# A change to a kernel

A Trainium2 kernel in raw Bass. Each change is traced through the code before it is run; then its result is given, and at the end why.

## The inputs

From the reference program:

~~~python
D_MODEL = 1024
BATCH = 1
SEQ = 512
DEPTH = 2
NORM_EPS = 1e-6
ROPE_BASE = 10000.0
RW_HEADS = 4
RW_HEAD_DIM = 64
RW_DIM = RW_HEADS * RW_HEAD_DIM
RW_DECAY_RANK = 32
RW_A_RANK = 32
RW_V_RANK = 32
RW_GATE_RANK = 64
RW_GN_EPS = 64e-5
RW_IN = 3 * RW_DIM + RW_DECAY_RANK + RW_A_RANK + RW_GATE_RANK
RET_HEADS = 4
RET_HEAD_DIM = 64
RET_DIM = RET_HEADS * RET_HEAD_DIM
RET_CHUNK = 128
RET_IN = 4 * RET_DIM
MLA_HEADS = 8
MLA_NOPE = 64
MLA_ROPE = 32
MLA_V = 64
MLA_Q_RANK = 384
MLA_KV_RANK = 256
MLA_DIM = MLA_HEADS * MLA_V
MLA_IN = MLA_Q_RANK + MLA_KV_RANK + MLA_ROPE
ATTN_BLOCK = 128
IN_DIM = RW_IN + RET_IN + MLA_IN
MIX_DIM = RW_DIM + RET_DIM + MLA_DIM
D_FF = -(-(8 * D_MODEL) // (3 * 256)) * 256
N_EVEN = (DEPTH + 1) // 2
N_ODD = DEPTH // 2
RG_WIDTH = D_MODEL
RG_HEADS = 8
RG_HEAD_DIM = RG_WIDTH // RG_HEADS
RG_CONV = 4
RG_C = 8.0
RG_CONV_LEFT = 2
SC_WIDTH = D_MODEL
SC_CONV = 3
SC_CONV_LEFT = 1
EVEN_IN = 2 * RG_WIDTH + 4 * SC_WIDTH
GLA_HEADS = 4
def setup_inputs(seed=0):
    out = dict(first_inputs(seed))
    for name, value in second_inputs(seed + 1).items():
        if name != "x":
            out[name + "_2"] = value
    return out
def setup_inputs(seed=0):
    import zlib
    import numpy as np
    out = dict(_drawn_inputs(seed))
    spreads = {}
    factors = {'rw_gn_b': 3.125,
     'rw_v0': 28.192,
     'mla_q_norm': 3.71,
     'rg_gate_b_2': 8.0,
     'rw_v1': 6.404,
     'rw_v2': 6.641}
    for name, (base, spread) in spreads.items():
        noise = np.random.default_rng([zlib.crc32(name.encode()), seed]).standard_normal(out[name].shape)
        drawn = base * np.exp(spread * noise) if base else spread * noise
        out[name] = jnp.asarray(drawn.astype(out[name].dtype))
    for name, factor in factors.items():
        out[name] = (out[name] * factor).astype(out[name].dtype)
    return out
~~~

## The kernel

This version passes the check below. Parts that the changes do not touch are left out, as marked.

~~~python
from contextlib import ExitStack
import numpy as np
import concourse.bass as bass
from concourse import mybir
ALU = mybir.AluOpType
ACT = mybir.ActivationFunctionType
F32 = mybir.dt.float32
F32R = mybir.dt.float32r
I32 = mybir.dt.int32
AX_X = mybir.AxisListType.X
P = 128
D = 1024
T = 512
NT = T // P
DT = D // P
DEPTH = 2
EPS = 1e-6
RW_H, RW_HD = 4, 64
RW_DIM = RW_H * RW_HD
# ... lines 20 to 22 left out
RW_CHUNK = 64
NC = T // RW_CHUNK
HALF_E = float(np.exp(-0.5))
RET_H = 4
MLA_H, MLA_NOPE, MLA_ROPE, MLA_V = 8, 64, 32, 64
# ... lines 28 to 57 left out
def _con(name, n):
    CON[name] = (sum(c for _, c in CON.values()), n)
_con("ident", P)
_con("ones", P)
_con("inv_freq", 2)
FIRST_CON = 2 * P + 2
for _name in ("ones64", "rot_ret", "upper", "upper_strict", "lower", "lower_strict",
              "upper_pair", "lower_pair", "causal"):
# ... lines 66 to 71 stand in the diff
NCON = sum(c for _, c in CON.values())
def constants():
    c = np.zeros((P, NCON), np.float32)
    def put(name, a):
        o, n = CON[name]
        c[:, o:o + n] = a
    i = np.arange(P)
# ... lines 79 to 89 left out
    put("rot_ret", rot)
    rot = np.zeros((P, MLA_ROPE))
    for m in range(MLA_ROPE):
        if m < 16:
            rot[MLA_NOPE + m + 16, m] = -1.0
# ... lines 95 to 100 stand in the diff
    put("lower_strict", same & (row > col))
    put("upper_pair", (row // 2 == col // 2) & (row < col))
    put("lower_pair", (row // 2 == col // 2) & (row > col))
    for b in LEVELS:
        put(f"lower_off{b}", (row // (2 * b) == col // (2 * b)) & (row // b > col // b))
    put("causal", np.where(col <= row, 0.0, NEG))
    inv = np.stack([
# ... lines 108 to 165 left out
        return np.concatenate([cols(w, s, P) for s in starts], axis=1)
# ... lines 167 to 210 left out
    return np.concatenate([out[name].ravel() for name, _ in slab_plan()])
# ... lines 212 to 215 left out
    def put(name, v):
        o, n = PAR[name]
        a[:, o:o + n] = v.reshape(n, P).T
    for l in range(DEPTH):
        for name, src in (("attn_norm", "attn_norm"), ("mu", "rw_mu"), ("w0", "rw_w0"), ("a0", "rw_a0"),
                          ("k_k", "rw_k_k"), ("k_a", "rw_k_a"), ("r_k", "rw_r_k"), ("gn_w", "rw_gn_w"),
                          ("gn_b", "rw_gn_b"), ("q_norm", "mla_q_norm"), ("kv_norm", "mla_kv_norm"),
                          ("ffn_norm", "ffn_norm")):
# ... lines 224 to 256 left out
        self.sem, self.value = None, 0
    def up(self, sem):
        self.given[id(sem)] = self.given.get(id(sem), 0) + 1
        self.sem, self.value = sem, self.given[id(sem)]
        return sem
    def next(self, sem, n=1):
        self.seen[id(sem)] = self.seen.get(id(sem), 0) + n
        return self.seen[id(sem)]
def two_blocks(nc, x_in, pos_in, slabs_in, par_in, small_in, gates_in, con_in, out):
    with ExitStack() as ctx:
        def sb(name, shape, dt=F32):
            return ctx.enter_context(nc.sbuf_tensor(name, shape, dt))
        def sem(name):
            return ctx.enter_context(nc.semaphore(name))
# ... lines 271 to 281 left out
        con = sb("con", [P, NCON])
# ... lines 283 to 289 left out
        stat = sb("stat", [P, 4, MLA_H * NT])
# ... lines 291 to 294 left out
        decay_end = sb("decay_end", [P, 2, NC])
        gla_dec = sb("gla_dec", [P, 3, 2, NC])
        banks = [ctx.enter_context(nc.psum_tensor(f"bank{i}", [P, T], F32)) for i in range(BANKS)]
        def A(t, n=1):
            return arena[:, t:t + n, :]
        def R(t):
            return arena_split[:, t, :]
        def flat(t, n):
            return arena[:, t:t + n, :].rearrange("p a b -> p (a b)")
        def cst(name):
            o, n = CON[name]
            return con[:, o:o + n]
# ... lines 307 to 316 left out
        high_ready, parts_ready = sem("high_ready"), sem("parts_ready")
        slab_loaded = [sem(f"slab_loaded{i}") for i in range(SLOTS)]
        psum_ready, act_released, dve_released = sem("psum_ready"), sem("act_released"), sem("dve_released")
        act_done, dve_done, pool_done = sem("act_done"), sem("dve_done"), sem("pool_done")
# ... lines 321 to 352 left out
        values_ready = sem("values_ready")
        r_decayed, k_decayed, k_carried = sem("r_decayed"), sem("k_decayed"), sem("k_carried")
# ... lines 355 to 362 stand in the diff
        conv_padded = sem("conv_padded")
        conv_ready = sem("conv_ready")
# ... lines 365 to 379 left out
        plan = slab_plan()
        slab_index = {name: n for n, (name, _) in enumerate(plan)}
        split_slabs = [name for name, _ in plan if is_split(name)]
        split_index = {name: n for n, name in enumerate(split_slabs)}
        HN_HIGH, HN_LOW = 31, 39
# ... lines 385 to 391 stand in the diff
        book = {}
        order = []
# ... lines 394 to 411 left out
        def finished(key):
            return book[key][0] + 1
        def bank(key):
            return banks[book[key][0] % BANKS]
        def taken(key):
            _, who, count = book[key]
            return released[who], count
        block = ctx.enter_context(nc.Block())
        @block.tensor
        def _(pe):
            cnt = Count()
            def group(key, owner):
                n = len(order)
                if n >= BANKS:
                    _, who, count = book[order[n - BANKS]]
                    pe.wait_ge(released[who], count)
                owned[owner].append(key)
                book[key] = (n, owner, len(owned[owner]))
                order.append(key)
                return banks[n % BANKS]
# ... lines 432 to 517 left out
            def mla(l):
# ... lines 519 to 540 left out
                for u in range(len(units) + 3):
# ... lines 542 to 556 left out
                    if 0 <= u - 3 < len(units):
# ... lines 558 to 560 left out
                        if w == 0:
                            pe.wait_ge(*taken(("vt", l, NT - 1)))
# ... lines 563 to 579 left out
                        gemm(("vgate", l, hp), "act", rows, [small[0:32, V2 + hp * P:V2 + (hp + 1) * P]],
                             [A(2)[0:32, 0, :]])
            def retention(l):
# ... lines 583 to 606 stand in the diff
                    gemm(("rss", l, hp), "act", rows, [cst("ones64")], [A(41 + hp)[:, 0, :]])
            def rwkv(l):
                pe.wait_ge(bonus_product_ready, cnt.next(bonus_product_ready))
                for hp in range(2):
                    gemm(("bonus", l, hp), "dve", rows, [cst("ones64")], [A(37 + hp)[:, 0, :]])
                pe.wait_ge(scan_inputs_ready, cnt.next(scan_inputs_ready))
                pe.wait_ge(values_ready, cnt.next(values_ready))
                for n, src in enumerate((14, 33, 35, 27)):
                    if src == 27:
                        pe.wait_ge(k_carried, cnt.next(k_carried))
                    for hp in range(2):
                        b = group(("tok", l, n, hp), "act")
                        for j in range(NT):
                            mm = pe.transpose(b[:, j * P:(j + 1) * P], A(src + hp)[:, 0, j * P:(j + 1) * P],
# ... lines 621 to 641 stand in the diff
                    for n, b in enumerate(LEVELS):
                        pe.wait_ge(lower_off_ready, cnt.next(lower_off_ready))
                        for e in range(2):
                            if n:
                                pe.wait_ge(*taken(("Xt", l, hp, n - 1, e)))
                            else:
                                pe.wait_ge(inverse_ready, cnt.next(inverse_ready))
                            bk = group(("T1", l, hp, n, e), "act")
                            for j in range(NT):
                                js = slice(j * P, (j + 1) * P)
                                mm = pe.matmul(bk[:, js], Lo[:, e, js], Xt[:, e, js], start=(j == 0), stop=(j == 3))
                            mm.then_inc(psum_ready, 1)
                        for e in range(2):
# ... lines 655 to 657 left out
                            bk = group(("Xt", l, hp, n, e), "dve")
                            for j in range(NT):
                                js = slice(j * P, (j + 1) * P)
                                mm = pe.matmul(bk[:, js], X[:, e, js], T1[:, e, js], start=(j == 0), stop=(j == 3))
                            mm.then_inc(psum_ready, 1)
                            if n < len(LEVELS) - 1:
                                bk = group(("X", l, hp, n, e), "dve")
                                for j in range(NT):
                                    js = slice(j * P, (j + 1) * P)
                                    mm = pe.matmul(bk[:, js], T1[:, e, js], X[:, e, js], start=(j == 0), stop=(j == 3))
                                mm.then_inc(psum_ready, 1)
                    for e in range(2):
                        pe.wait_ge(*taken(("Xt", l, hp, len(LEVELS) - 1, e)))
                    bk = group(("MV", l, hp), "act")
                    pe.wait_ge(*taken(("tok", l, 0, 1)))
                    for j in range(NT):
                        for e in range(2):
                            js = slice(j * P, (j + 1) * P)
                            c0 = j * P + e * 64
# ... lines 677 to 688 stand in the diff
                    for j in range(NT):
                        for e in range(2):
                            js = slice(j * P, (j + 1) * P)
                            c0 = j * P + e * 64
                            mm = pe.matmul(bk[:, c0:c0 + 64], Xt[:, e, js], A(35 + hp)[:, 0, c0:c0 + 64],
# ... lines 694 to 744 stand in the diff
                for hp in range(2):
                    pe.wait_ge(y_squares_ready, cnt.next(y_squares_ready))
                    gemm(("yvar", l, hp), "act", rows, [cst("ones64")], [A(51 + hp)[:, 0, :]])
            pe.wait_ge(ones_loaded, 16)
            for l in range(DEPTH):
# ... lines 750 to 776 left out
                for m in range(DT // 2):
                    w = out_weights(m)
                    bk = group(("o", l, m), "dve")
# ... lines 780 to 797 left out
                            split_gemm(("up", l, 0), "dve", split_tiles(both, DT * P, DT), fn_parts, parts_step)
# ... lines 799 to 827 left out
            for m in range(2):
                w = split_tiles(split_slab(f"even_out{m}"), 0, 2 * DT)
                bk = group(("eo", m), "act")
# ... lines 831 to 883 left out
            def gla_scores(hd):
                pe.wait_ge(gla_inputs_ready, cnt.next(gla_inputs_ready))
                for d in range(2):
                    b = group(("gs", hd, d), "dve")
                    for j in range(NT):
                        js = slice(j * P, (j + 1) * P)
                        mm = pe.matmul(b[:, js], gla_t(hd, d, 2)[:, js], gla_t(hd, d, 1)[:, js], start=(j == 0), stop=(j == NT - 1))
                    mm.then_inc(psum_ready, 1)
                for d in range(2):
                    b = group(("gkt", hd, d), "act")
                    for j in range(NT):
                        js = slice(j * P, (j + 1) * P)
                        mm = pe.transpose(b[:, js], gla_t(hd, d, 0)[:, js], cst("ident"))
# ... lines 897 to 913 stand in the diff
                    pe.wait_ge(*taken(("gkv", hd, d, GLA_PARTS[-1])))
                for eh in range(2):
                    b = group(("go", hd, eh), "act")
                    for j in range(NT):
                        js = slice(j * P, (j + 1) * P)
                        pe.matmul(b[:, js], gv(j)[:, hd * 256 + eh * P:hd * 256 + (eh + 1) * P], A(GLA_PT + hd % 2)[:, 0, js],
# ... lines 920 to 942 left out
            for m in range(DT // 2):
                w = split_tiles(split_slab(f"odd_out{m // 2}"), (m % 2) * DT * P, DT)
                bk = group(("oo", m), "act")
# ... lines 946 to 960 left out
        def _(act):
            cnt = Count()
            f = act.activation
            def copy_out(key, dst, rows=slice(0, P), n=T, scale=1.0, func=ACT.Copy):
                act.wait_ge(psum_ready, finished(key))
                b = bank(key)
                f(dst, b[rows, 0:n], func, scale=scale).then_inc(cnt.up(act_released), 1)
# ... lines 968 to 994 left out
            for l in range(DEPTH):
# ... lines 996 to 1071 left out
                for hp in range(2):
                    ins = f(A(hp)[:, 0, :], A(12 + hp)[:, 0, :], ACT.Square, scale=pr(f"k_k{l}", hp))
# ... lines 1074 to 1087 left out
                if l:
                    for hp in range(2):
                        act.wait_ge(psum_ready, finished(("vgate", l, hp)))
                        b = bank(("vgate", l, hp))
                        f(A(hp)[:, 0, :], b[:, :], ACT.Sigmoid, bias=pr(f"v0{l}", hp)).then_inc(cnt.up(act_released), 1)
                for hp in range(2):
                    act.wait_ge(psum_ready, finished(("ry", l, hp)))
                    b = bank(("ry", l, hp))
                    f(A(39 + hp)[:, 0, :], b[:, :], ACT.Copy).then_inc(cnt.up(act_done), 1)
                    f(A(41 + hp)[:, 0, :], b[:, :], ACT.Square).then_inc(cnt.up(act_released), 1)
# ... lines 1098 to 1101 left out
                for n in range(4):
                    for hp in range(2):
                        dst = A((41, 43, 45, 47)[n], 2).rearrange("p a (j d) -> p (a j) d", d=RW_DIM)
                        act.wait_ge(psum_ready, finished(("tok", l, n, hp)))
                        b = bank(("tok", l, n, hp))
                        f(dst[:, :, hp * P:(hp + 1) * P], b[:, :].rearrange("p (j d) -> p j d", d=P),
                                     ACT.Copy).then_inc(cnt.up(act_released), 1)
                for hp in range(2):
                    for e in range(2):
                        copy_out(("L", l, hp, e), A(17 + e)[:, 0, :])
                    if hp == 0:
                        act.wait_ge(mix_ret_ready, cnt.next(mix_ret_ready))
                        for i in range(2):
                            copy_out(("z", l, 2, i), A(39 + i)[:, 0, :])
                    for n in range(len(LEVELS)):
# ... lines 1117 to 1133 stand in the diff
                    f(A(51 + hp)[:, 0, :], A(49 + hp)[:, 0, :], ACT.Square).then_inc(cnt.up(y_squares_ready), 1)
                for hp in range(2):
                    deviation(("yvar", l, hp), A(51 + hp)[:, 0, :], RW_HD, 1)
                act.wait_ge(mix_rw_ready, cnt.next(mix_rw_ready))
                for k in MIX_ORDER[6:8]:
                    high(MIX_HIGH[k], A(k)[:, 0, :])
# ... lines 1140 to 1310 left out
        def _(dve):
            cnt = Count()
            tt, stt, ts, cp = dve.tensor_tensor, dve.scalar_tensor_tensor, dve.tensor_scalar, dve.tensor_copy
            MUL, ADD, SUB, MAX, MIN = ALU.mult, ALU.add, ALU.subtract, ALU.max, ALU.min
# ... lines 1315 to 1401 left out
            for l in range(DEPTH):
# ... lines 1403 to 1550 left out
                for u in range(MLA_H * NT + 3):
# ... lines 1552 to 1571 left out
                    if w >= 0:
# ... lines 1573 to 1577 left out
                        ts(A(43 + i)[:, 0, hd * 64:(hd + 1) * 64], b[:, 0:64], stat[:, 3, w:w + 1], None,
                                      MUL).then_inc(cnt.up(dve_released), 1)
                r_, k_, v_ = (lambda hp: A(10 + hp)[:, 0, :]), (lambda hp: A(12 + hp)[:, 0, :]), (
                    lambda hp: A(14 + hp)[:, 0, :])
                def removal_key():
# ... lines 1583 to 1586 left out
                    for hp in range(2):
                        invert(("kks", l, hp), 31 + hp)
                        stt(A(31 + hp)[:, 0, :], k_(hp), pr(f"k_k{l}", hp), A(31 + hp)[:, 0, :], MUL, MUL).then_inc(cnt.up(dve_done), 1)
                def keys():
                    for hp in range(2):
                        a = A(29 + hp)[:, 0, :]
                        dve.wait_ge(*taken(("z", l, 1, hp)))
                        ts(A(37 + hp)[:, 0, :], a, pr(f"k_a{l}", hp), oka[:, l, hp:hp + 1], MUL, ADD).then_inc(cnt.up(dve_done), 1)
                        dve.wait_ge(cnt.sem, cnt.value)
                        tt(k_(hp), k_(hp), A(37 + hp)[:, 0, :], MUL).then_inc(cnt.up(dve_done), 1)
                        tt(a, a, A(31 + hp)[:, 0, :], MUL).then_inc(cnt.up(dve_done), 1)
                        dve.wait_ge(cnt.sem, cnt.value)
                        stt(A(37 + hp)[:, 0, :], r_(hp), pr(f"r_k{l}", hp), k_(hp), MUL, MUL).then_inc(cnt.up(bonus_product_ready if hp else dve_done), 1)
                def decayed():
                    dve.wait_ge(decays_ready, cnt.next(decays_ready, 4))
                    for hp in range(2):
                        stt(A(33 + hp)[:, 0, :], A(31 + hp)[:, 0, :], -1.0, A(33 + hp)[:, 0, :], MUL, MUL).then_inc(cnt.up(dve_done), 1)
# ... lines 1604 to 1608 left out
                    for hp in range(2):
                        end = decay_end[:, hp, :, None].broadcast_to((P, NC, RW_CHUNK))
# ... lines 1611 to 1629 stand in the diff
                    y = A(39 + hp)[:, 0, :]
                    tt(y, y, A(hp)[:, 0, :], MUL).then_inc(cnt.up(dve_done), 1)
# ... lines 1632 to 1634 left out
                for hp in range(2):
                    dve.wait_ge(psum_ready, finished(("bonus", l, hp)))
                    b = bank(("bonus", l, hp))
                    tt(A(37 + hp)[:, 0, :], b[:, :], v_(hp), MUL).then_inc(cnt.up(dve_released), 1)
                prepare(f"out{l}_0")
                def bc(name):
                    return cst(name)[:, None, :].broadcast_to((P, NT, P))
                def four(ap):
                    return ap.rearrange("p (j t) -> p j t", t=P)
                for hp in range(2):
                    Xt, X = A(23, 2), A(21, 2)
                    for e in range(2):
                        dve.wait_ge(psum_ready, finished(("N", l, hp, e)))
                        b = bank(("N", l, hp, e))
                        tt(four(Xt[:, e, :]), four(b[:, :]), bc("upper_pair"), MUL).then_inc(cnt.up(dve_released), 1)
                        dve.wait_ge(*taken(("L", l, hp, e)))
                        tt(four(X[:, e, :]), four(A(17 + e)[:, 0, :]), bc("lower_pair"), MUL).then_inc(cnt.up(dve_done), 1)
                    dve.wait_ge(cnt.sem, cnt.value)
                    for e in range(2):
                        tt(four(X[:, e, :]), four(X[:, e, :]), bc("ident"), ADD).then_inc(cnt.up(dve_done), 1)
                        tt(four(Xt[:, e, :]), four(Xt[:, e, :]), bc("ident"), ADD).then_inc(cnt.up(inverse_ready), 1)
                    for e in range(2):
                        dve.wait_ge(psum_ready, finished(("M", l, hp, e)))
                        b = bank(("M", l, hp, e))
                        tt(four(A(51 + e)[:, 0, :]), four(b[:, :]), bc("upper_strict"), MUL).then_inc(cnt.up(dve_released), 1)
                    for n in range(len(LEVELS)):
                        for e in range(2):
                            for which, M in (("Xt", Xt), ("X", X))[:1 if n == len(LEVELS) - 1 else 2]:
                                if n:
                                    dve.wait_ge(*taken((which, l, hp, n - 1, e)))
                                dve.wait_ge(psum_ready, finished((which, l, hp, n, e)))
# ... lines 1666 to 1711 stand in the diff
                    dve.wait_ge(psum_ready, finished(("ymean", l, hp)))
                    b = bank(("ymean", l, hp))
                    y = A(49 + hp)[:, 0, :]
                    stt(y, b[:, :], -1.0 / RW_HD, y, MUL, ADD).then_inc(cnt.up(dve_released), 1)
                for hp in range(2):
                    invert(("yvar", l, hp), 51 + hp)
                    y = A(49 + hp)[:, 0, :]
                    stt(y, y, pr(f"gn_w{l}", hp), A(51 + hp)[:, 0, :], MUL, MUL).then_inc(cnt.up(dve_done), 1)
                    dve.wait_ge(cnt.sem, cnt.value)
                    stt(y, y, pr(f"gn_b{l}", hp), A(37 + hp)[:, 0, :], ADD, ADD).then_inc(cnt.up(dve_done), 1)
# ... lines 1722 to 1773 left out
            def gated(m):
# ... lines 1775 to 1783 left out
                for d in range(2):
# ... lines 1785 to 1788 left out
                    step = slice(None) if d == 0 else slice(None, None, -1)
# ... lines 1790 to 1973 left out
        def _(pool):
            cnt = Count()
            pool.wait_ge(con_loaded, 16)
            for l in range(DEPTH):
                pool.wait_ge(krope_ready, cnt.next(krope_ready))
                pool.wait_ge(psum_ready, finished(("rv", l, 1)))
                src = A(30)[64:96]
                pool.tensor_copy(A(31, 8)[64:96], src.broadcast_to((32, 8, T))).then_inc(cnt.up(krope_spread), 1)
# ... lines 1982 to 1984 left out
                if l:
                    pool.tensor_tensor(first, first, v, ALU.subtract).then_inc(cnt.up(pool_done), 1)
                    pool.wait_ge(*taken(("vgate", l, 1)))
                    pool.wait_ge(cnt.sem, cnt.value)
                    pool.tensor_tensor(first, first, gate, ALU.mult).then_inc(cnt.up(pool_done), 1)
# ... lines 1990 to 1996 left out
                pool.tensor_tensor(A(12, 2), A(12, 2), A(35, 2), ALU.mult).then_inc(cnt.up(k_decayed), 1)
# ... lines 1998 to 2001 left out
                pool.tensor_tensor(chunked(27), chunked(12), end, ALU.mult).then_inc(cnt.up(k_carried), 1)
                pool.wait_ge(cnt.sem, cnt.value)
                for hp in range(2):
                    pool.wait_ge(*taken(("L", l, hp, 1)))
                    for n, b in enumerate(LEVELS):
                        if n:
                            pool.wait_ge(psum_ready, finished(("T1", l, hp, n - 1, 1)))
                        mask = cst(f"lower_off{b}")[:, None, :].broadcast_to((P, 2 * NT, P))
# ... lines 2010 to 2015 stand in the diff
                if m:
                    pool.wait_ge(cnt.sem, cnt.value)
                    pool.tensor_tensor(total, total, A(m)[:, 0, :], ALU.add).then_inc(
                        cnt.up(odd_squares_summed if m == DT - 1 else pool_done), 1)
                else:
                    pool.tensor_copy(total, A(m)[:, 0, :]).then_inc(cnt.up(pool_done), 1)
        @block.sync
        def _(sp):
# ... lines 2024 to 2028 left out
            sp.dma_start(con[:, 0:FIRST_CON], con_in[:, 0:FIRST_CON]).then_inc(ones_loaded, 16)
            at = 0
            for n, (name, cols) in enumerate(plan):
# ... lines 2032 to 2037 left out
                src = slabs_in[at:at + P * cols].rearrange("(p n) -> p n", p=P)
                sp.dma_start(ring[:, n % SLOTS, 0:cols], src).then_inc(slab_loaded[n % SLOTS], 16)
# ... lines 2040 to 2042 left out
                if n == 2:
                    sp.dma_start(con[:, FIRST_CON:], con_in[:, FIRST_CON:]).then_inc(con_loaded, 16)
# ... lines 2045 to 2074 left out
~~~

## The check

Each version is built for the chip and then run in the instruction-level simulator with its race detector on. The run must end, and the outputs must be finite and agree with the reference within bounds. A version can fail by a data race, a semaphore race, a deadlock, NaN or inf, wrong values, a read of memory that it has not written, or a refusal by the build. The simulator fills memory that was never written with NaN and refuses most reads of bytes that still belong to an earlier tile.

## Change 1, to the kernel above

~~~diff
--- before.py
+++ after.py
@@ -66,6 +66,7 @@
     _con(_name, P)
 for _b in LEVELS:
     _con(f"lower_off{_b}", P)
+_con("ident_heads", RW_HD)
 _con("rot_mla", MLA_ROPE)
 _con("decay", RET_H * T)
 _con("carry", T)
@@ -95,6 +96,7 @@
         else:
             rot[MLA_NOPE + m - 16, m] = 1.0
     put("rot_mla", rot)
+    put("ident_heads", np.eye(P)[:, :RW_HD] + np.eye(P)[:, RW_HD:])
     put("upper", same & (row <= col))
     put("upper_strict", same & (row < col))
     put("lower", same & (row >= col))
@@ -355,8 +357,10 @@
         bonus_product_ready = sem("bonus_product_ready")
         lower_off_ready = sem("lower_off_ready")
         inverse_ready = sem("inverse_ready")
-        state_input_ready = sem("state_input_ready")
+        end_diagonal_ready = sem("end_diagonal_ready")
+        transition_ready = sem("transition_ready")
         state_ready = sem("state_ready")
+        outputs_ready = sem("outputs_ready")
         y_squares_ready = sem("y_squares_ready")
         mix_rw_ready = sem("mix_rw_ready")
         silu_used = sem("silu_used")
@@ -385,7 +389,7 @@
         FN_HIGH, FN_LOW = list(range(37, 45)), [10, 11, 12, 30, 45, 46, 47, 48]
         HN_HIGHS, HN_LOWS = list(range(HN_HIGH, HN_HIGH + DT)), list(range(HN_LOW, HN_LOW + DT))
         MIX_ORDER = (4, 5, 6, 7, 2, 3, 0, 1)
-        MIX_HIGH = {4: 33, 5: 34, 6: 35, 7: 36, 2: 31, 3: 32, 0: 25, 1: 26}
+        MIX_HIGH = {4: 33, 5: 34, 6: 35, 7: 36, 2: 45, 3: 46, 0: 25, 1: 26}
         EVEN_ORDER = (8, 9, 10, 11, 12, 13, 14, 0, 1, 2, 3, 4, 5, 6, 15, 7)
         FF_HIGH, FF_LOW = list(range(13, 24)), list(range(24, 30)) + [4, 5, 6, 7, 52]
         slab_group = {}
@@ -583,24 +587,24 @@
                 for hp in range(2):
                     if hp == 0:
                         pe.wait_ge(ret_rope_ready, cnt.next(ret_rope_ready))
-                    for e in range(2):
-                        r = slice(64 * e, 64 * e + 64)
-                        for j in range(NT):
+                    for j in range(NT):
+                        for e in range(2):
+                            r = slice(64 * e, 64 * e + 64)
                             gemm(("rs", l, 2 * hp + e, j), "dve", rows, [A(19 + hp)[r, 0, j * P:(j + 1) * P]],
                                  [A(17 + hp)[r, 0, j * P:T]], N=T - j * P)
                 for hp in range(2):
                     b = group(("ry", l, hp), "act")
-                    for e in range(2):
-                        off = 0
-                        for j in range(NT):
+                    off = 0
+                    for j in range(NT):
+                        n = T - j * P
+                        for e in range(2):
                             hd = 2 * hp + e
                             pe.wait_ge(*taken(("rs", l, hd, j)))
-                            n = T - j * P
                             pt = flat(43 + 5 * hp, 5)[:, e * 1280 + off:e * 1280 + off + n]
                             mm = pe.matmul(b[64 * e:64 * e + 64, j * P:T],
                                            flat(21, 2)[:, j * RW_DIM + hd * 64:j * RW_DIM + (hd + 1) * 64], pt,
                                            start=(j == 0), stop=(j == NT - 1))
-                            off += n
+                        off += n
                     mm.then_inc(psum_ready, 1)
                 for hp in range(2):
                     pe.wait_ge(*taken(("ry", l, hp)))
@@ -621,21 +625,21 @@
                                               cst("ident"))
                         mm.then_inc(psum_ready, 1)
                 Af, Bf, Kf, Rf = 33, 29, 12, 10
-                def gram(key, owner, left, right, hp, e):
-                    b = group(key, owner)
-                    r = slice(64 * e, 64 * e + 64)
+                def gram(name, owner, left, right, hp):
+                    pair_of = [group((name, l, hp, e), owner) for e in range(2)]
                     for j in range(NT):
-                        mm = pe.matmul(b[:, j * P:(j + 1) * P], A(left + hp)[r, 0, j * P:(j + 1) * P],
-                                       A(right + hp)[r, 0, j * P:(j + 1) * P], start=(j == 0), stop=(j == NT - 1))
-                    mm.then_inc(psum_ready, 1)
+                        for e, b in enumerate(pair_of):
+                            r = slice(64 * e, 64 * e + 64)
+                            mm = pe.matmul(b[:, j * P:(j + 1) * P], A(left + hp)[r, 0, j * P:(j + 1) * P],
+                                           A(right + hp)[r, 0, j * P:(j + 1) * P], start=(j == 0), stop=(j == NT - 1))
+                            if j == NT - 1:
+                                mm.then_inc(psum_ready, 1)
                 def tokm(t, j, hd):
                     return flat(t, 2)[:, j * RW_DIM + hd * 64:j * RW_DIM + (hd + 1) * 64]
                 for hp in range(2):
-                    for e in range(2):
-                        gram(("L", l, hp, e), "act", Af, Bf, hp, e)
-                        gram(("N", l, hp, e), "dve", Bf, Af, hp, e)
-                    for e in range(2):
-                        gram(("M", l, hp, e), "dve", Kf, Af, hp, e)
+                    gram("L", "act", Af, Bf, hp)
+                    gram("N", "dve", Bf, Af, hp)
+                    gram("M", "dve", Kf, Af, hp)
                     if hp == 0:
                         low_rank(l, 2, slice(64, 128))
                     Xt, X, Lo, T1 = A(23, 2), A(21, 2), A(19, 2), A(49, 2)
@@ -677,12 +681,13 @@
                             mm = pe.matmul(bk[:, c0:c0 + 64], A(51 + e)[:, 0, js], tokm(41, j, 2 * hp + e),
                                            start=(j == 0 and e == 0), stop=(j == 3 and e == 1))
                     mm.then_inc(psum_ready, 1)
-                    bk = group(("WT", l, hp), "act")
-                    for e in range(2):
-                        for j in range(NT):
+                    bk = group(("W", l, hp), "act")
+                    for j in range(NT):
+                        for e in range(2):
                             js = slice(j * P, (j + 1) * P)
-                            mm = pe.matmul(bk[64 * e:64 * e + 64, js], tokm(43, j, 2 * hp + e), Xt[:, e, js],
-                                           start=(j == 0), stop=(j == 3))
+                            c0 = j * P + e * 64
+                            mm = pe.matmul(bk[:, c0:c0 + 64], Xt[:, e, js], tokm(43, j, 2 * hp + e),
+                                           start=(j == 0 and e == 0), stop=(j == 3 and e == 1))
                     mm.then_inc(psum_ready, 1)
                     pe.wait_ge(*taken(("MV", l, hp)))
                     bk = group(("U", l, hp), "act")
@@ -694,51 +699,76 @@
                                            start=(j == 0 and e == 0), stop=(j == 3 and e == 1))
                     mm.then_inc(psum_ready, 1)
                 state = flat(14, 3)
-                own = [(name, left, hp, e) for hp in range(2) for e in range(2) for name, left in (("RB", Bf), ("RK", Kf))]
-                def own_scores(n):
-                    name, left, hp, e = own[n]
-                    gram((name, l, hp, e), "dve", left, Rf, hp, e)
-                for c in range(NC):
-                    j, r = c // 2, slice(64 * (c % 2), 64 * (c % 2) + 64)
-                    cs = slice(c * 64, (c + 1) * 64)
-                    if c:
-                        pe.wait_ge(state_ready, cnt.next(state_ready))
+                def chunk_products(name, owner, terms):
+                    ways = [group((name, l, n), owner) for n in range(2)]
+                    for c0 in range(0, NC - 1, 2):
+                        j = c0 // 2
+                        for hp in range(2):
+                            o = j * P + hp * 64
+                            for n, (left, right) in enumerate(terms):
+                                for e in range(2):
+                                    hd = 2 * hp + e
+                                    for c in range(c0, min(c0 + 2, NC - 1)):
+                                        r = slice(64 * (c % 2), 64 * (c % 2) + 64)
+                                        mm = pe.matmul(ways[c % 2][64 * e:64 * e + 64, o:o + 64], tokm(left, j, hd)[r],
+                                                       tokm(right, j, hd)[r], start=(c < 2 and hp == 0 and n == 0),
+                                                       stop=(c + 2 >= NC - 1 and hp == 1 and n == len(terms) - 1))
+                    mm.then_inc(psum_ready, 2)
+                def own_scores(name, left, hp):
+                    gram(name, "dve", left, Rf, hp)
+                def read_keys(hp):
+                    bk = group(("read", l, hp), "dve")
+                    for e in range(2):
+                        pe.wait_ge(*taken(("RB", l, hp, e)))
+                    for j in range(NT):
+                        js = slice(j * P, (j + 1) * P)
                         for e in range(2):
-                            bk = group(("sa", l, c, e), "dve")
+                            mm = pe.matmul(bk[64 * e:64 * e + 64, js], tokm(25, j, 2 * hp + e), A(17 + 2 * hp + e)[:, 0, js],
+                                           start=(j == 0), stop=(j == NT - 1))
+                    mm.then_inc(psum_ready, 1)
+                outputs_of = []
+                def own_outputs(hp):
+                    bk = group(("y", l, hp), "act")
+                    outputs_of.append(bk)
+                    for e in range(2):
+                        pe.wait_ge(*taken(("RK", l, hp, e)))
+                    for j in range(NT):
+                        js = slice(j * P, (j + 1) * P)
+                        for src, scores in ((31, 17), (41, 21)):
+                            for e in range(2):
+                                mm = pe.matmul(bk[64 * e:64 * e + 64, js], tokm(src, j, 2 * hp + e),
+                                               A(scores + 2 * hp + e)[:, 0, js], start=(j == 0 and src == 31), stop=False)
+                    mm.then_inc(psum_ready, 1)
+                pe.wait_ge(*taken(("U", l, 1)))
+                chunk_products("G", "dve", ((25, 45),))
+                chunk_products("Nc", "act", ((45, 31), (47, 41)))
+                for hp in range(2):
+                    own_scores("RB", Bf, hp)
+                fillers = {1: lambda: own_scores("RK", Kf, 0), 2: lambda: own_scores("RK", Kf, 1), 3: lambda: read_keys(0),
+                           4: lambda: read_keys(1), 5: lambda: own_outputs(0), 6: lambda: own_outputs(1)}
+                pe.wait_ge(transition_ready, cnt.next(transition_ready))
+                for c in range(1, NC - 1):
+                    pe.wait_ge(state_ready, cnt.next(state_ready))
+                    bk = group(("st", l, c), "dve")
+                    for hp in range(2):
+                        o = hp * 64
+                        for e in range(2):
                             er = slice(64 * e, 64 * e + 64)
-                            for hp in range(2):
-                                mm = pe.matmul(bk[r, hp * 64:(hp + 1) * 64], A(25 + hp)[er, 0, cs],
-                                               state[er, c * P + hp * 64:c * P + (hp + 1) * 64],
-                                               start=(hp == 0), stop=(hp == 1))
-                            mm.then_inc(psum_ready, 1)
-                        own_scores(c)
-                    pe.wait_ge(state_input_ready, cnt.next(state_input_ready))
-                    if c < NC - 1:
-                        bk = group(("st", l, c), "dve")
+                            mm = pe.matmul(bk[er, o:o + 64], A(49 + c % 2)[er, 0, c // 2 * P + o:c // 2 * P + o + 64],
+                                           state[er, c * P + o:c * P + o + 64], start=(hp == 0), stop=(hp == 1))
+                    mm.then_inc(psum_ready, 1)
+                    fillers[c]()
+                for hp in range(2):
+                    pe.wait_ge(*taken(("read", l, hp)))
+                pe.wait_ge(state_ready, cnt.next(state_ready))
+                for hp, bk in enumerate(outputs_of):
+                    for c in range(1, NC):
+                        cs = slice(c * 64, (c + 1) * 64)
                         for e in range(2):
-                            for hp in range(2):
-                                hd = 2 * hp + e
-                                o = bk[64 * e:64 * e + 64, hp * 64:(hp + 1) * 64]
-                                mm = pe.matmul(o, tokm(45, j, hd)[r], tokm(27, j, hd)[r], start=(hp == 0), stop=False)
-                                mm = pe.matmul(o, tokm(47, j, hd)[r], tokm(41, j, hd)[r], start=False, stop=(hp == 1))
-                        mm.then_inc(psum_ready, 1)
-                    if c == 0:
-                        own_scores(0)
-                for hp in range(2):
-                    bk = group(("y", l, hp), "act")
-                    for e in range(2):
-                        er, hd = slice(64 * e, 64 * e + 64), 2 * hp + e
-                        pe.wait_ge(*taken(("RB", l, hp, e)))
-                        pe.wait_ge(*taken(("RK", l, hp, e)))
-                        for j in range(NT):
-                            js = slice(j * P, (j + 1) * P)
-                            pe.matmul(bk[er, js], tokm(27, j, hd), A(17 + 2 * hp + e)[:, 0, js], start=(j == 0), stop=False)
-                            pe.matmul(bk[er, js], tokm(41, j, hd), A(21 + 2 * hp + e)[:, 0, js], start=False, stop=False)
-                        for c in range(1, NC):
-                            cs = slice(c * 64, (c + 1) * 64)
+                            er = slice(64 * e, 64 * e + 64)
                             mm = pe.matmul(bk[er, cs], state[er, c * P + hp * 64:c * P + (hp + 1) * 64],
                                            A(Rf + hp)[er, 0, cs], start=False, stop=(c == NC - 1))
-                    mm.then_inc(psum_ready, 1)
+                    mm.then_inc(outputs_ready, 1)
                 for hp in range(2):
                     pe.wait_ge(*taken(("y", l, hp)))
                     gemm(("ymean", l, hp), "dve", rows, [cst("ones64")], [A(49 + hp)[:, 0, :]])
@@ -897,17 +927,19 @@
                     mm.then_inc(psum_ready, 1)
                 if hd >= 2:
                     gla_squares(hd - 2)
+                for d in range(2):
+                    pe.wait_ge(*taken(("gkt", hd, d)))
                 for steps in GLA_PARTS:
-                    for d in range(2):
-                        pe.wait_ge(*taken(("gkt", hd, d)))
-                        b = group(("gkv", hd, d, steps), "dve")
-                        for i, step in enumerate(steps):
+                    ways = [group(("gkv", hd, d, steps), "dve") for d in range(2)]
+                    for i, step in enumerate(steps):
+                        for d, b in enumerate(ways):
                             c = step if d == 0 else NC - 1 - step
                             j, r = c // 2, slice(64 * (c % 2), 64 * (c % 2) + 64)
                             mm = pe.matmul(b[:, i * 256:(i + 1) * 256], A(GLA_KT + d)[r, 0, j * P:(j + 1) * P],
                                            gv(j)[r, hd * 256:(hd + 1) * 256], start=(i == 0),
                                            stop=(i == len(steps) - 1))
-                        mm.then_inc(psum_ready, 1)
+                            if i == len(steps) - 1:
+                                mm.then_inc(psum_ready, 1)
             def gla_outputs(hd):
                 pe.wait_ge(gla_pt_ready, cnt.next(gla_pt_ready))
                 for d in range(2):
@@ -1117,17 +1149,19 @@
                         for e in range(2):
                             copy_out(("T1", l, hp, n, e), A(49 + e)[:, 0, :])
                     copy_out(("MV", l, hp), A(35 + hp)[:, 0, :])
-                    copy_out(("WT", l, hp), A(25 + hp)[:, 0, :])
-                    act.wait_ge(psum_ready, finished(("U", l, hp)))
-                    b = bank(("U", l, hp))
-                    dst = A(31, 2).rearrange("p a (j d) -> p (a j) d", d=RW_DIM)
-                    f(dst[:, :, hp * P:(hp + 1) * P], b[:, :].rearrange("p (j d) -> p j d", d=P), ACT.Copy).then_inc(cnt.up(act_released), 1)
+                    for name, to in (("W", 25), ("U", 31)):
+                        act.wait_ge(psum_ready, finished((name, l, hp)))
+                        b = bank((name, l, hp))
+                        dst = A(to, 2).rearrange("p a (j d) -> p (a j) d", d=RW_DIM)
+                        f(dst[:, :, hp * P:(hp + 1) * P], b[:, :].rearrange("p (j d) -> p j d", d=P), ACT.Copy).then_inc(cnt.up(act_released), 1)
+                for n in range(2):
+                    copy_out(("Nc", l, n), A(27 + n)[:, 0, 0:(4 - n) * P], n=(4 - n) * P)
                 for k in MIX_ORDER[0:4]:
                     high(MIX_HIGH[k], A(k)[:, 0, :])
-                act.wait_ge(*taken(("sa", l, NC - 1, 1)))
                 for k in MIX_ORDER[4:6]:
                     high(MIX_HIGH[k], A(k)[:, 0, :])
                 for hp in range(2):
+                    act.wait_ge(outputs_ready, cnt.next(outputs_ready))
                     copy_out(("y", l, hp), A(49 + hp)[:, 0, :])
                 for hp in range(2):
                     act.wait_ge(*taken(("ymean", l, hp)))
@@ -1611,19 +1645,20 @@
                         chunked = lambda t: A(t + hp)[:, 0, :].rearrange("p (c t) -> p c t", t=RW_CHUNK)
                         tt(chunked(35), chunked(29), end, MUL).then_inc(cnt.up(scan_inputs_ready if hp else dve_done), 1)
                 o, _ = CON["decay"]
-                for hd in range(RET_H):
+                for hp in range(2):
                     off = 0
                     for j in range(NT):
                         n = T - j * P
-                        dve.wait_ge(psum_ready, finished(("rs", l, hd, j)))
-                        b = bank(("rs", l, hd, j))
-                        dst = flat(43 + 5 * (hd // 2), 5)[:, (hd % 2) * 1280 + off:(hd % 2) * 1280 + off + n]
-                        tt(dst, b[:, 0:n], con[:, o + hd * T:o + hd * T + n], MUL).then_inc(cnt.up(dve_released), 1)
+                        for hd in (2 * hp, 2 * hp + 1):
+                            dve.wait_ge(psum_ready, finished(("rs", l, hd, j)))
+                            b = bank(("rs", l, hd, j))
+                            dst = flat(43 + 5 * hp, 5)[:, (hd % 2) * 1280 + off:(hd % 2) * 1280 + off + n]
+                            tt(dst, b[:, 0:n], con[:, o + hd * T:o + hd * T + n], MUL).then_inc(cnt.up(dve_released), 1)
                         off += n
-                    if hd == 1:
+                        if hp == 1 and j == 1:
+                            keys()
+                    if hp == 0:
                         removal_key()
-                    if hd == 2:
-                        keys()
                 decayed()
                 for hp in range(2):
                     invert(("rss", l, hp), hp)
@@ -1666,46 +1701,40 @@
                                 b = bank((which, l, hp, n, e))
                                 tt(M[:, e, :], M[:, e, :], b[:, :], ADD).then_inc(cnt.up(dve_released), 1)
                 state = flat(14, 3)
-                U = A(31, 2).rearrange("p a (j d) -> p (a j) d", d=RW_DIM)
-                SA = A(27, 2).rearrange("p a (j d) -> p (a j) d", d=RW_DIM)
-                dve.wait_ge(*taken(("U", l, 1)))
-                def own_scores(n):
-                    hp, e, name, to = n // 4, n // 2 % 2, ("RB", "RK")[n % 2], (17, 21)[n % 2]
-                    dve.wait_ge(psum_ready, finished((name, l, hp, e)))
-                    b = bank((name, l, hp, e))
-                    tt(four(A(to + 2 * hp + e)[:, 0, :]), four(b[:, :]), bc("upper"), MUL).then_inc(cnt.up(dve_released), 1)
-                for c in range(NC):
-                    j, r = c // 2, slice(64 * (c % 2), 64 * (c % 2) + 64)
-                    if c:
-                        for e in range(2):
-                            dve.wait_ge(psum_ready, finished(("sa", l, c, e)))
-                            b = bank(("sa", l, c, e))
-                            by_pair = lambda x: x[r, j, :].rearrange("p (a e d) -> p a e d", a=2, e=2)[:, :, e, :]
-                            tt(by_pair(SA), b[r, 0:P].rearrange("p (a d) -> p a d", a=2), by_pair(U), ADD).then_inc(cnt.up(dve_released), 1)
-                        dve.wait_ge(cnt.sem, cnt.value)
-                        cp(stat[:, 0, 0:1], stat[:, 1, 0:1]).then_inc(cnt.up(state_input_ready), 1)
-                        own_scores(c)
-                    else:
-                        cp(SA[r, j, :], U[r, j, :]).then_inc(cnt.up(state_input_ready), 1)
-                    if c < NC - 1:
-                        dve.wait_ge(psum_ready, finished(("st", l, c)))
-                        b = bank(("st", l, c))
-                        new = state[:, (c + 1) * P:(c + 2) * P]
-                        if c:
-                            old = state[:, c * P:(c + 1) * P]
-                            for hp in range(2):
-                                hs = slice(hp * 64, hp * 64 + 64)
-                                ins = stt(new[:, hs], old[:, hs], decay_end[:, hp, c:c + 1], b[:, hs], MUL, ADD)
-                                if hp:
-                                    ins.then_inc(cnt.up(dve_released), 1)
-                                else:
-                                    ins.then_inc(cnt.up(dve_done), 1)
-                        else:
-                            cp(new, b[:, 0:P]).then_inc(cnt.up(dve_released), 1)
-                        dve.wait_ge(cnt.sem, cnt.value)
-                        cp(stat[:, 0, 0:1], stat[:, 1, 0:1]).then_inc(cnt.up(state_ready), 1)
-                        if c == 0:
-                            own_scores(0)
+                dve.wait_ge(end_diagonal_ready, cnt.next(end_diagonal_ready))
+                for n in range(2):
+                    dve.wait_ge(psum_ready, finished(("G", l, 1)))
+                    width = (NC - 1 + 1 - n) // 2 * P
+                    tt(A(49 + n)[:, 0, 0:width], bank(("G", l, n))[:, 0:width], A(51 + n)[:, 0, 0:width],
+                       ADD).then_inc(cnt.up(dve_released), 1)
+                dve.wait_ge(cnt.sem, cnt.value)
+                cp(stat[:, 0, 0:1], stat[:, 1, 0:1]).then_inc(cnt.up(transition_ready), 1)
+                def own_scores(name, hp):
+                    to = {"RB": 17, "RK": 21}[name]
+                    for e in range(2):
+                        dve.wait_ge(psum_ready, finished((name, l, hp, e)))
+                        b = bank((name, l, hp, e))
+                        tt(four(A(to + 2 * hp + e)[:, 0, :]), four(b[:, :]), bc("upper"), MUL).then_inc(cnt.up(dve_released), 1)
+                def read_keys(hp):
+                    dve.wait_ge(psum_ready, finished(("read", l, hp)))
+                    r = A(10 + hp)[:, 0, :]
+                    tt(r, r, bank(("read", l, hp))[:, :], ADD).then_inc(cnt.up(dve_released), 1)
+                fillers = {1: lambda: own_scores("RK", 0), 2: lambda: own_scores("RK", 1), 3: lambda: read_keys(0),
+                           4: lambda: read_keys(1)}
+                for n in range(2):
+                    dve.wait_ge(*taken(("Nc", l, n)))
+                cp(state[:, P:2 * P], A(27)[:, 0, 0:P]).then_inc(cnt.up(state_ready), 1)
+                for hp in range(2):
+                    own_scores("RB", hp)
+                for c in range(1, NC - 1):
+                    dve.wait_ge(psum_ready, finished(("st", l, c)))
+                    new = state[:, (c + 1) * P:(c + 2) * P]
+                    tt(new, bank(("st", l, c))[:, 0:P], A(27 + c % 2)[:, 0, c // 2 * P:(c // 2 + 1) * P],
+                       ADD).then_inc(cnt.up(dve_released), 1)
+                    dve.wait_ge(cnt.sem, cnt.value)
+                    cp(stat[:, 0, 0:1], stat[:, 1, 0:1]).then_inc(cnt.up(state_ready), 1)
+                    if c in fillers:
+                        fillers[c]()
                 for k in MIX_ORDER[0:6]:
                     low(k, A(k)[:, 0, :], MIX_HIGH[k])
                 for hp in range(2):
@@ -2010,6 +2039,12 @@
                         pool.tensor_tensor(A(19, 2).rearrange("p e (j t) -> p (e j) t", t=P),
                                                   A(17, 2).rearrange("p e (j t) -> p (e j) t", t=P), mask,
                                                   ALU.mult).then_inc(cnt.up(lower_off_ready), 1)
+                pool.wait_ge(psum_ready, finished(("MV", l, 1)))
+                for n in range(2):
+                    diagonal = A(51 + n)[:, 0, :].rearrange("p (j a d) -> p j a d", a=2, d=RW_HD)
+                    eye = cst("ident_heads")[:, None, None, :].broadcast_to((P, NT, 2, RW_HD))
+                    ends = decay_end[:, :, n::2].rearrange("p a j -> p j a")[:, :, :, None].broadcast_to((P, NT, 2, RW_HD))
+                    pool.tensor_tensor(diagonal, eye, ends, ALU.mult).then_inc(cnt.up(end_diagonal_ready if n else pool_done), 1)
             total = A(8)[:, 0, :]
             for m in range(DT):
                 pool.wait_ge(residual_square_ready, m + 1)
~~~

### Trace

1. The diff, in order.
   - Constant `ident_heads` is added: 64 columns, after the FIRST_CON part.
   - `state_input_ready` goes; `end_diagonal_ready`, `transition_ready` and `outputs_ready` come.
   - MIX_HIGH for 2, 3 moves from tiles 31, 32 to 45, 46.
   - PE: `rs`, `ry`, `gram` and `gkv` interleave e or d. W replaces WT. The chunk recurrence becomes G, Nc, `st`, `read` and split `y`.
   - ACT: W goes into A(25,2); Nc into 27, 28; the wait on `sa` goes; `y` waits on `outputs_ready`.
   - DVE: `rs` order; a new state loop.
   - Pool: diagonals into 51, 52.

2. Constant. `np.eye(P)[:, :64] + np.eye(P)[:, 64:]` is 128x64, matching `_con("ident_heads", RW_HD)`. It falls in the second DMA, and Pool waits `con_loaded` at 16. Growth is 256 bytes per partition.

3. Release order. `taken` uses counts given at `group` time, so each owner must release in group order.
   - `rs`: PE now goes hp, j, e; DVE goes hp, j, hd. Equal. `keys()` previously followed hd 2, after 12 `rs`; now it follows hp 1, j 1, after 8+4 = 12.
   - `gram`: the order becomes L,L,N,N,M,M. ACT takes L,L, then z, T1, MV, W, U; DVE takes N,N,M,M.
   - DVE groups on PE: G0, G1, RB×4, st1, RK×2, st2, RK×2, st3, read0, st4, read1, st5, st6. DVE releases G, G, RB×4, then st c with the same fillers.
   - ACT: Nc0, Nc1, y0, y1. Equal.

4. psum_ready. In `gram`, at j=3, e=0 increments and then e=1, in group order. In `chunk_products` the last matmul is c=6, in `ways[0]`; `ways[1]` ended at c=5. One increment of 2 follows both, since matmuls complete in program order (the Trainium skill, TensorE page). Is an increment of 2 legal? The skill speaks of compute semaphores stepping by 1, though raw Bass lets the caller give the amount; a small doubt remains.

5. Bank waits. Numbering G0 as 0: st1 is 8 and waits G0; RK00 9 waits G1; RK01 10 waits Nc0; st2 11 waits Nc1; RK10 12 waits RB00; st3 14 waits RB10; read0 15 waits RB11; y0 19 waits st2; y1 21 waits RK11. DVE finishes RB before its st loop and needs only G, Nc, the diagonal and RB for that. The chain runs forward, with no cycle.

6. state_ready. DVE increments at the copy of state 1 and at c=1..6, seven. PE waits at c=1..6 and once before `y`, seven. transition_ready, end_diagonal_ready and outputs_ready: 1 and 1, 1 and 1, 2 and 2 per layer. They accumulate equally over layers.

7. Accumulation bits. Could a start clear a neighbour's sum? G, bank c%2: at c=0 and c=1, hp=0, e=0 it clears quadrants 0-1, e=1 quadrants 2-3; hp=1 and later c start False on cleared columns and overwrite. Nc's second term (n=1) adds onto n=0. `y`: start at j=0, src 31, for each e; columns of later j find clear bits; src 41 adds, and the final state products add later. No other group gets that bank meanwhile, since its release comes only from ACT's `y` copy.

8. Row tiles. In G, rows 64·(c%2) always write bank c%2, so the two row tiles use separate banks. In `st` and final `y`, row tile e writes partitions 64e to 64e+63 of one bank. The vendor warning names a bank; the Trainium skill's PSUM page measured the collision within bank × quadrant and found different quadrants clean for pairs of engines. Here the quadrants are disjoint, and old final `y` joined both row halves in one bank too. `rs` and `gkv` give each interleaved row tile its own bank: for `gkv`, step and 7-step have opposite parity.

9. Arithmetic. Old WT was tokm(43)ᵀXt, [k,t]; new W is Xtᵀ tokm(43), [t,k], stored token-major like U. G gives out[i,k] = sum W[t,i]B[t,k]; used as lhsT it yields BᵀW state. Old sa was W·state+U, and st was BᵀSA+KᵀV+decay·old. New: (G+diag)ᵀ·state + Nc, with Nc = BᵀU+KᵀV. The diagonal at [p,j,hp,d] is eye(p%64,d)·decay_end[p,hp,2j+n]. Output: stateᵀ(R + Wᵀ·RB) + UᵀRB + VᵀRK. Equal.

10. Widths. n=0: 8//2·128=512, chunks 0,2,4,6. n=1: 7//2·128=384, chunks 1,3,5. Nc copies (4-n)·128 likewise. At c=6 the read is A(27) columns 384:512, A(49) columns 384:512; at c=5 A(28), A(50) columns 256:384. All are written. State 7 ends at column 1024 of 1536.

11. Tile reuse.
   - A(51+n): Pool waits on `MV` of hp 1, the last reader of M. Later ACT squares come after `taken(ymean)`, after DVE's G add. Only the n=1 op increments end_diagonal_ready; does it cover n=0? Each Q7 core takes instructions in strict FIFO, and completion joins all cores, so core k's n=0 part precedes.
   - A(49+n): T1 products finish before G on PE; DVE waits G. `y` overwrites after `outputs_ready`, after st6.
   - A(27), A(28): the `tok` transposes precede Nc on PE.
   - A(10+hp): DVE adds `read` after psum_ready for it, which follows RB and RK of both hp on PE; final `y` waits `taken(("read", l, hp))`.
   - A(17..24): written after Nc is done, past Lo, Xt and T1 reads.
   - A(45,46): ACT writes high parts after the Nc wait, past the G and Nc reads; U in 31, 32 stays for `own_outputs`. FN_LOW also holds 45, 46, but the norm needs every `o` product first; the lines between are left out.
   - A(26): W at hp 0 now writes both tiles, where WT wrote only 25. Its earlier reader is left out; the printed grams read 10, 12, 29, 33 only.

12. Removed wait on `sa`. It kept ACT from overwriting U in 31, 32. Those tiles are no longer MIX_HIGH. Sources A(2), A(3) are covered by `mix_ret_ready`, already waited on at hp 0.

13. `read_keys` on PE waits RB of both e and reads W; `taken(("U", l, 1))` covers W, released earlier by ACT. `own_outputs` waits RK, and RB was waited on before in `read_keys`. Does ACT read `y` early, as psum_ready rises at the partial sum? `act.wait_ge(outputs_ready, ...)` stands before `copy_out`, and its increment follows the last state product of that hp.

14. Pool operands. `decay_end[:, :, n::2]` gives 4 chunks; output, eye and ends are all [128,4,2,64], in SBUF, dims within partition plus three. DVE adds take one PSUM input each.

15. `gkv`: both banks are acquired before either fill; they wait on groups eight earlier, none of them this pair. The moved `gkt` waits name ACT copies of transposes that PE has already issued.

16. Weighing. No certain fault appears. The riskiest access is the split `y` accumulation, resumed after its psum_ready; it closes with `outputs_ready` and the held bank. The remaining doubts are unseen users of 26, 45 and 46 and the increment of 2. The forecast is a pass.

Verdict before the run: it passes the check (chance of passing: 78 in 100).

### Result

The version failed with a data race.

~~~text
RaceCondition: Single-core race (core 0)
WRITE(arena_split_51) without proper synchronization with prior op READ(arena_split_51) which is PE instruction #1606, but this WRITE is only synchronized with PE instructions through #1591.
Prior Instruction I-2249 :  PE Matmult out=[dt.float32@bank6_set:[[512, 128], [1, 512]]] in=[dt.float32r@arena_split_51_set+23040:[[27136, 128], [1, 512]], dt.float32r@ring_low_set+256:[[4096, 128], [1, 128]]] start_tensor_calc=False stop_tensor_calc=False tile_size=(128, 128) tile_position=(0, 0) 
Current Instruction I-14380 : DVE TensorScalarPtr wait:S[high_ready]>=21 out=[dt.float32r@arena_split_51_set+23040:[[27136, 128], [1, 512]]] in=[dt.float32@h_set+2048:[[4096, 128], [1, 512]], dt.float32@par_set+40:[[250, 128], [1, 1]], dt.float32@arena_split_51_set+20992:[[27136, 128], [1, 512]]] op0=AluOpType.mult reverse0=False op1=AluOpType.subtract reverse1=False apply_transpose=False is_tensor_scalar_addr=False is_scalar_tensor_tensor=True is_tensor_tensor_scan=False negate_second_output=False  update:S[parts_ready]++1
~~~

## Trying a fix

Rows of arena_split_51 are 27136 = 53·512 elements. Both accesses start at 23040 = 45·512: tile 45. PE #1606 reads it with a ring_low weight, likely as MIX_HIGH[2] in an `o` product. DVE writes it from h at 2048 = 4·512 and tile 41 (20992/512): FN_HIGH[4] is 41, FN_LOW[4] is 45. DVE is ordered only after PE #1591. This scaled low part takes h without an inverse norm, so a finished h tile likely suffices while other `o` products still read. The change's MIX_HIGH entries 45, 46 set this off; step 11 dismissed the overlap. Repair needs tiles outside both FN lists. 31, 32 served before, but `own_outputs` now reads U there, so ACT must wait for `y` of hp 1's partial sum; this mends 46 too.

~~~diff
--- before.py
+++ after.py
@@ -390,5 +390,5 @@
         HN_HIGHS, HN_LOWS = list(range(HN_HIGH, HN_HIGH + DT)), list(range(HN_LOW, HN_LOW + DT))
         MIX_ORDER = (4, 5, 6, 7, 2, 3, 0, 1)
-        MIX_HIGH = {4: 33, 5: 34, 6: 35, 7: 36, 2: 45, 3: 46, 0: 25, 1: 26}
+        MIX_HIGH = {4: 33, 5: 34, 6: 35, 7: 36, 2: 31, 3: 32, 0: 25, 1: 26}
         EVEN_ORDER = (8, 9, 10, 11, 12, 13, 14, 0, 1, 2, 3, 4, 5, 6, 15, 7)
         FF_HIGH, FF_LOW = list(range(13, 24)), list(range(24, 30)) + [4, 5, 6, 7, 52]
@@ -1159,4 +1159,5 @@
                 for k in MIX_ORDER[0:4]:
                     high(MIX_HIGH[k], A(k)[:, 0, :])
+                act.wait_ge(psum_ready, finished(("y", l, 1)))
                 for k in MIX_ORDER[4:6]:
                     high(MIX_HIGH[k], A(k)[:, 0, :])
~~~

Tiles 31 and 32 lie outside FN_HIGH and FN_LOW, and the psum_ready of `y`, hp 1, follows every read of U. That increment needs only DVE's RK releases and state loop, all before DVE's low parts, so the new ACT wait closes no cycle. Counts and space stay. The `o` products return to tiles used before the change. The remaining risk is a second fault later in the program that the first stop hid. Chance of passing: 84 in 100.

The patched version passed the check.

The pass confirms that the clash on tile 45 is gone and that no second fault stood behind it; the patched version was not run on a chip. The patch cures the fault. It gives up ACT's overlap of high parts 2 and 3 with the state loop.

"Repair needs tiles outside both FN lists" is too strong: changing the FN lists, or a wait, could also serve. "Needs only" omits the Pool diagonals and ACT's `Nc` copies, both earlier. The `o` reader rests on left-out lines.

## Why change 1 failed

The rule, from the message, is that a write must be ordered after earlier reads of its bytes. Before the change `MIX_HIGH`, with 25, 26 and 31 to 36, shared no tile with `FN_HIGH` or `FN_LOW`; that protected these lines without a wait.

A chip is exposed too: the Trainium skill's architecture page says that engines run in parallel and that unsynchronised access to the same memory is a real hazard. Wrong values on a chip: not run.

The trace in hindsight. Step 11 reached the exact place and closed it wrongly: "FN_LOW also holds 45, 46, but the norm needs every `o` product first". That was assumed, and nothing printed supports it. The message tells against it: the write has no normalisation sum among its operands, and its order after PE stops short of the read.

The printed code gave the warning. `FN_LOW` stands just above `MIX_HIGH`, as context in the same hunk, and the diff adds no wait for the two tiles that they come to share. Losing disjointness should have raised the race above the other doubts.

Step 16 kept 45 and 46 only as a remainder and still forecast a pass. Its other two doubts, tile 26 and the increment of 2, are unchanged in the patched version and did not fail there. The bank numbers of step 5 and the widths of step 10 recount correctly. What step 8 says of `gkv` is shown there within one step only: `r` follows `c % 2`, so each bank keeps to one row tile where a part of `GLA_PARTS`, whose values are left out, holds steps of one parity. `gkv` is not in the reported fault.

To carry over. When a change moves one entry of a hand-made tile map, intersect the new map with every neighbouring map that was disjoint from it before. For each shared tile, name what orders the writer of either map after the last reader of the other: a wait, a chain of waits, or the order of one engine where that suffices. A presumed data dependency is not enough.
